# A change to a kernel

A Trainium2 kernel in raw Bass. Each change is traced through the code before it is run; then its result is given, and at the end why.

## The inputs

From the reference program:

~~~python
D_MODEL = 1024
BATCH = 1
SEQ = 128
DEPTH = 1
DEC_BATCH = 1
DEC_SEQ = 512
PAST_LEN = 128
F32 = jnp.float32
GRID_W = 64
D_MIX = 512
A_HEADS = 8
A_HD = 64
A_LORA_W = 64
A_LORA_A = 64
A_LORA_G = 128
B_HEADS = 8
B_HD = 64
WIN_R = 8
WIN_C = 16
C_GROUP = 16
C_GROUPS = D_MIX // C_GROUP
C_STATE = 64
N_EXPERTS = 64
TOP_K = 8
N_GROUPS = 8
TOPK_GROUPS = 4
D_EXPERT = 128
D_SHARED = 128
ROUTED_SCALE = 2.5
LN_EPS = 1e-5
GN_EPS = 64e-5
NEG = -1e30
Q_BLOCK = 128
DN_ALPHA = (2 * DEPTH) ** 0.25
DN_BETA = (8 * DEPTH) ** -0.25
A_COLS = 3 * D_MIX + 2 * A_LORA_W + 2 * A_LORA_A + A_LORA_G
IN_COLS = A_COLS + 3 * D_MIX + D_MIX + 3 * D_MODEL
kernel_name = 'hybrid_rwkv7_natten_s5_moe_diffusion_step'
~~~

The reference program's inputs, by name, type and shape:

~~~text
x_prompt: float32 [1, 128, 1024]
x_sample: float32 [1, 512, 1024]
c: float32 [1, 1024]
cache_na_k: float32 [1, 1, 8, 128, 64]
cache_na_v: float32 [1, 1, 8, 128, 64]
state_rwkv: float32 [1, 1, 2, 8, 64, 64]
state_s5_re: float32 [1, 1, 2, 32, 64]
state_s5_im: float32 [1, 1, 2, 32, 64]
c_ctx: float32 [1024]
w_ada: float32 [1, 1024, 6144]
b_ada: float32 [1, 6144]
w_in: float32 [1, 1024, 7040]
rwkv_mu: float32 [1, 1920]
rwkv_w0: float32 [1, 2, 512]
rwkv_w2: float32 [1, 2, 64, 512]
rwkv_a0: float32 [1, 2, 512]
rwkv_a2: float32 [1, 2, 64, 512]
rwkv_g2: float32 [1, 128, 512]
rwkv_kk: float32 [1, 512]
rwkv_ka: float32 [1, 512]
rwkv_rk: float32 [1, 512]
rwkv_gn_g: float32 [1, 512]
rwkv_gn_b: float32 [1, 512]
na_rpb: float32 [1, 8, 15, 31]
s5_a_re: float32 [1, 2, 32, 64]
s5_a_im: float32 [1, 2, 32, 64]
s5_log_dt: float32 [1, 2, 32]
s5_b_re: float32 [1, 32, 64, 16]
s5_b_im: float32 [1, 32, 64, 16]
s5_c_re: float32 [1, 32, 16, 64]
s5_c_im: float32 [1, 32, 16, 64]
s5_d: float32 [1, 512]
s5_w_glu: float32 [1, 512, 512]
s5_b_glu: float32 [1, 512]
w_branch: float32 [1, 3, 512, 1024]
w_out: float32 [1, 1024, 1024]
ln1_g: float32 [1, 1024]
ln1_b: float32 [1, 1024]
router_w: float32 [1, 1024, 64]
router_bias: float32 [1, 64]
exp_w_gate: float32 [1, 64, 1024, 128]
exp_w_up: float32 [1, 64, 1024, 128]
exp_w_down: float32 [1, 64, 128, 1024]
sh_w_gate: float32 [1, 1024, 128]
sh_w_up: float32 [1, 1024, 128]
sh_w_down: float32 [1, 128, 1024]
ln2_g: float32 [1, 1024]
ln2_b: float32 [1, 1024]
~~~

## The kernel

This version passes the check below. Parts that the changes do not touch are left out, as marked.

~~~python
import itertools
from contextlib import ExitStack
import concourse.bass as bass
from concourse import mybir
from concourse.alu_op_type import AluOpType as ALU
F32 = mybir.dt.float32
F32R = mybir.dt.float32r
I32 = mybir.dt.int32
U32 = mybir.dt.uint32
ACT = mybir.ActivationFunctionType
AX = mybir.AxisListType
ds = bass.ds
P = 128
D = 1024
KT = D // P
TS, TP = 512, 128
N = TS + TP
NT = N // P
MIX = 512
MT = MIX // P
HEADS, HD = 8, 64
ACOLS = 3 * MIX + 2 * 64 + 2 * 64 + 128
RT = ACOLS // P
QCOL, KCOL, VCOL, UCOL, GCOL = ACOLS, ACOLS + MIX, ACOLS + 2 * MIX, ACOLS + 3 * MIX, ACOLS + 4 * MIX
# ... lines 25 to 62 left out
        eng.wait_ge(sem, v)
G_N, G_CH, G_ST = 32, 16, 64
GP = G_N // 2
CH = 8
NCS, NCP = TS // CH, TP // CH
NC = NCS + NCP
TWO_PI_HI, TWO_PI_LO = 6.28125, 0.0019353071795864769
ROUND = 12582912.0
R_T, K_T, V_T, LW_T, LA_T, LG_T = 0, MT, 2 * MT, 3 * MT, 3 * MT + 1, 3 * MT + 2
LEVELS = 7
U_R, U_KK, U_SIG, U_KD, U_BD = 0, 1, 2, 4, 6
# ... lines 74 to 84 stand in the diff
LORA_TAU = {21: (0, 1, 2), 22: (3, 4, 5), 23: (6, 7, 8), 24: (9, 10, 11), 25: (12, 13), 26: (14, 15)}
KP_TAU = {RT + 1 + q: q for q in range(MT)}
VT_TAU = {21 + t: t for t in range(NT)}
ST_TAU = 17
def s5_powers(pw, sign, d):
    step = 1 if d == 0 else -1
    return [pw[:, c, ::step, sign, d].rearrange("p e j -> p j e").unsqueeze(3).to_broadcast([P, GP, CH, G_CH]) for c in range(2)]
def s5_cmul(eng, link, out_re, out_im, xr, xi, yr, yi, t, negate_im=False):
    eng.tensor_tensor(out_re, xr, yr, ALU.mult)
    link(eng.tensor_tensor(t, xi, yi, ALU.mult))
    yield
# ... lines 96 to 99 left out
    yield
    if negate_im:
        link(eng.scalar_tensor_tensor(out_im, out_im, -1.0, t, ALU.mult, ALU.subtract))
    else:
        link(eng.tensor_tensor(out_im, out_im, t, ALU.add))
    yield
def front_phase(nc, m, a):
    with ExitStack() as ctx:
        def sb(name, shape, dt=F32):
            return ctx.enter_context(nc.sbuf_tensor(name, shape, dt))
        def pb(name, shape):
            return ctx.enter_context(nc.psum_tensor(name, shape, F32))
        zr = sb("zr", [P, RT, ZW])
        w_ada = zr[:].rearrange("p t c -> p (t c)")[:, 0:2 * KT * 512].rearrange("p (b k n) -> p b k n", b=2, k=KT)
        hT = m.hT
        w_in = sb("w_in_sb", [P, 4, KT, P])
        ad = sb("w_ad_sb", [P, 2, KT // 2, 2 * P])
        zst = sb("z_st", [P, 2, N])
        nb, zs = sb("rw_nb", [P, 2, ZW - 2]), sb("rw_zs", [P, 2, ZW - 2])
        prow = nb[0:NPCOL, 0, 0:P]
        blk = sb("rw_blk", [P, P])
        tx, ty = sb("rw_tx", [P, P], I32), sb("rw_ty", [P, P], I32)
        mu2, ka1 = sb("rw_mu2", [P, 2, RT]), sb("rw_ka1", [P, MT])
        ps_s, ps_p = pb("ps_s", [P, 2, 512]), pb("ps_p", [P, 2, 512])
        ps_ad = pb("ps_ad", [P, 512])
        px = [pb(f"ps_x{i}", [P, 512]) for i in range(3)]
        s_in = sb("rw_sin", [HD, 2, HEADS, HD])
        s5c = ctx.enter_context(ExitStack())
        def s5b(name, shape):
            return s5c.enter_context(nc.sbuf_tensor(name, shape, F32))
        atd = s5b("s5_at", [P, 2, GP, CH, G_CH])
        vtd = s5b("s5_vt", [P, 2, GP, CH, G_CH])
        tmp_d, tmp_p = s5b("s5_tmpd", [P, GP, CH, G_CH]), s5b("s5_tmpp", [P, GP, CH, G_CH])
        pt = tmp_d[:].rearrange("p j t h -> p (j t h)")[:, 0:512].rearrange("p (a i c d j) -> p a i c d j", a=2, i=4, c=2, d=2)
        xs = s5b("s5_xs", [P, NT * D])
        x_sb = xs[:].rearrange("p (t d) -> p t d", t=NT)
        tt = xs[:, 0:G_N * P].rearrange("p (g q) -> p g q", g=G_N)
        at_more = s5b("s5_atx", [P, 2, 512])
        at_st = [xs[:, G_N * P + b * 512:G_N * P + (b + 1) * 512] for b in range(2)] + [at_more[:, b] for b in range(2)]
        rows = s5b("s5_rows", [P, P])
        crow = s5b("s5_crow", [P, 2, 2, P])
        dt_row, dt = s5b("s5_dt_row", [P, 2, GP, 2]), s5b("s5_dt", [P, 2, GP])
        w = s5b("s5_w", [P, 16, 2, GP])
        pw = s5b("s5_pw", [P, 2, CH, 2, 2, GP])
        b_sb, bb = s5b("s5_b", [P, 2, GP, G_CH]), s5b("s5_bb", [P, 2, 2, GP, G_CH])
        c_sb = s5b("s5_c", [P, 2, GP, G_CH])
        msk, tm2 = s5b("s5_msk", [P, 2, CH, G_CH]), s5b("s5_tm2", [P, 4, P])
        s5c.close()
        kk = sb("rw_kk", [P, MT, N])
        sq, rn = sb("rw_sq", [P, 2, N]), sb("rw_rn", [P, 2, N])
        w2, a2 = sb("rw_w2", [P, MIX]), sb("rw_a2", [P, MIX])
        sg, bds = sb("rw_sg", [P, 4, N]), sb("rw_bd", [P, 2, N])
        vts = sb("rw_vt", [P, 2, MIX])
        lgs = sb("rw_lg", [P, N])
        vst = sb("zv_st", [P, 2, MIX])
        kp_sb = sb("kp_sb", [P, MIX])
        adr = zst[0:2, :, 0:512]
# ... lines 157 to 162 stand in the diff
         m.s_z_out1, m.s_pad, m.s_mu, m.s_nb, m.s_zs, m.s_sh, m.s_kp_mm, m.s_kp, m.s_kp_out, m.s_v_mm, m.s_v_sb, m.s_v_out0,
         m.s_v_out1, m.s_nv_out, m.s_cm, m.s_cm_mm, m.s_cmT, m.s_cm_out, m.s_late, m.s_part, m.s_adr, m.s_adt, m.s_cc, m.s_cc_mm, m.s_ht2) = sems(
            nc, m, "s_c s_x s_b0 s_b1 s_w0 s_w1 s_w2 s_w3 s_a0 s_a1 s_ident s_pcol_mm s_pcol s_silu s_ada s_mod s_xt_mm s_ht "
            "s_z_mm s_z_act s_z_dve s_ad_mm s_z_out0 s_z_out1 s_pad s_mu s_nb s_zs s_sh s_kp_mm s_kp s_kp_out s_v_mm "
            "s_v_sb s_v_out0 s_v_out1 s_nv_out s_cm s_cm_mm s_cmT s_cm_out s_late s_part s_adr s_adt s_cc s_cc_mm s_ht2")
        (m.s_p5, m.s_p5c, m.s_d5, m.s_p5b, m.s_p5_mm, m.s_c5_mm, m.s_pc, m.s_csb, m.s_dt, m.s_sin, m.s_exps, m.s_dve5,
         m.s_pl5, m.s_bb, m.s_msk0, m.s_msk, m.s_vt, m.s_at, m.s_at_mm, m.s_at_sb, m.s_at_o0, m.s_at_o1, m.s_at_o2, m.s_at_o3, m.s_t_mm, m.s_tm,
         m.s_t_sb, m.s_vt_out, m.s_tt_out) = sems(
            nc, m, "s_p5 s_p5c s_d5 s_p5b s_p5_mm s_c5_mm s_pc s_csb s_dt s_sin s_exps s_dve5 s_pl5 s_bb s_msk0 s_msk s_vt "
            "s_at s_at_mm s_at_sb s_at_o0 s_at_o1 s_at_o2 s_at_o3 s_t_mm s_tm s_t_sb s_vt_out s_tt_out")
        (m.r_w, m.r_st, m.r_pool, m.r_blk, m.r_lev, m.r_st_mm, m.r_sm, m.r_act, m.r_kk, m.r_sq, m.r_n_mm, m.r_rt, m.r_dve,
         m.r_kkn, m.r_lora, m.r_mm, m.r_sg, m.r_bd, m.r_kd, m.r_v_mm, m.r_v_sb, m.r_v_o0, m.r_v_o1, m.r_o0, m.r_o1, m.r_o2,
         m.r_o3, m.r_bo0, m.r_bo1, m.r_spill, m.r_km) = sems(
            nc, m, "r_w r_st r_pool r_blk r_lev r_st_mm r_sm r_act r_kk r_sq r_n_mm r_rt r_dve r_kkn r_lora r_mm r_sg r_bd r_kd "
            "r_v_mm r_v_sb r_v_o0 r_v_o1 r_o0 r_o1 r_o2 r_o3 r_bo0 r_bo1 r_spill r_km")
        land_b, land_w, land_a = [m.s_b0, m.s_b1], [m.s_w0, m.s_w1, m.s_w2, m.s_w3], [m.s_a0, m.s_a1]
        z_out, v_out, at_out = [m.s_z_out0, m.s_z_out1], [m.s_v_out0, m.s_v_out1], [m.s_at_o0, m.s_at_o1, m.s_at_o2, m.s_at_o3]
        vt_out, sg_out, bd_out = [m.r_v_o0, m.r_v_o1], [m.r_o0, m.r_o1, m.r_o2, m.r_o3], [m.r_bo0, m.r_bo1]
        w_ada_t = a["w_ada"].rearrange("(k p) n -> p k n", p=P)
# ... lines 182 to 187 stand in the diff
            return kind, f, d
        def overlay_free(eng):
            eng.wait_ge(m.s_tt_out, 16)
            eng.wait_ge(m.s_vt_out, 64)
            for n in range(4):
                eng.wait_ge(at_out[n], 16 * 4)
        def last_z_out(tau):
            return 16 * ((tau - RT) // 2 + 1)
        def out_lora(sp, n):
            kind, f, d = lora(n)
            if kind == 0:
# ... lines 199 to 205 left out
        with nc.Block() as block:
            @block.sync
            def _(sp):
                def tile_in(i):
                    if i < NZ:
# ... lines 211 to 222 left out
                        sp.wait_ge(m.s_ada, j - 1)
                    sp.dma_start(w_ada[:, j % 2], w_ada_t[:, :, ts512(j)]).then_inc(land_b[j % 2], 16)
                    for t in ((), (0, 1), (2,), (3, 4))[j]:
                        x_in(t)
                for i in range(4):
                    tile_in(i)
                sp.dma_start(s_in[:], a["state_rwkv"].rearrange("d h v k -> v d h k")).then_inc(m.r_st, 16)
                for j in range(2):
                    ada_in(j)
                for tau in range(NZ):
                    for n in LORA_TAU.get(tau - 1, ()):
# ... lines 234 to 240 stand in the diff
                    if tau - 1 in AT_TAU:
                        d, j4 = AT_TAU[tau - 1]
                        for c in range(2):
                            n = 8 * d + 2 * j4 + c
                            sp.wait_ge(m.s_at_sb, n + 1)
                            sp.dma_start(m.at_dram[c, d, :, 512 * j4:512 * j4 + 512], at_st[n % 4]).then_inc(at_out[n % 4], 16)
                    if tau == 5 or tau == 13:
                        d = tau // 10
                        sp.wait_ge(m.s_vt, d + 1)
                        for c in range(2):
                            sp.dma_start(m.vt_dram[c, d], vtd[:, c].rearrange("p j t h -> p (j t h)")).then_inc(m.s_vt_out, 16)
# ... lines 252 to 260 left out
                    if tau == 18:
                        sp.wait_ge(m.s_sh, RT)
                        sp.dma_start(m.u_dram[U_R], zr[:, R_T:R_T + MT, 0:N]).then_inc(m.r_spill, 16)
                    if tau == 22:
                        sp.wait_ge(m.r_kkn, MT)
                        sp.dma_start(m.u_dram[U_KK], kk[:]).then_inc(m.r_spill, 16)
                        sp.wait_ge(m.r_lora, 2)
                        sp.dma_start(m.lg_dram, lgs[:]).then_inc(m.r_spill, 16)
                    if tau - 1 in VT_TAU:
                        t = VT_TAU[tau - 1]
                        sp.wait_ge(m.r_v_sb, t + 1)
                        sp.dma_start(m.vtok_dram[t], vts[:, t % 2]).then_inc(vt_out[t % 2], 16)
# ... lines 273 to 282 stand in the diff
                    for j in LATE_TAU.get(NZ + t, ()):
                        if j + 2 < ADA_LATE:
                            sp.wait_ge(m.s_late, j + 1)
                            ada_in(j + 2)
                    sp.wait_ge(m.s_v_sb, t + 1)
                    sp.dma_start(m.zv_dram[t], vst[:, t % 2]).then_inc(v_out[t % 2], 16)
                sp.dma_start(a["new_v"].rearrange("h t d -> t h d"),
                             vst[:, (NT - 1) % 2].rearrange("p (h d) -> p h d", h=HEADS)).then_inc(m.s_nv_out, 16)
                sp.wait_ge(m.s_kp, 1)
# ... lines 292 to 299 stand in the diff
                sp.wait_ge(vt_out[1], 16 * (NT // 2))
                for r in range(4):
                    sp.wait_ge(sg_out[r], 16 * 4)
                for r in range(2):
                    sp.wait_ge(bd_out[r], 16 * 4)
                sp.wait_ge(m.r_spill, 48)
                sp.wait_ge(m.s_nv_out, 16)
                sp.wait_ge(m.s_kp_out, 16)
                sp.wait_ge(m.s_cm_out, 16)
            @block.gpsimd
            def _(pool):
# ... lines 311 to 320 left out
                for c, name in enumerate(("s5_b_re", "s5_b_im")):
                    for e in range(2):
                        pool.dma_start(b_sb[e * G_ST:(e + 1) * G_ST, c],
                                       a[name].rearrange("(j e) p h -> e p j h", e=2)[e]).then_inc(m.s_p5b, 16)
                for c, name in enumerate(("s5_c_re", "s5_c_im")):
                    for j in range(GP):
                        pool.dma_start(crow[(j % 8) * G_CH:(j % 8 + 1) * G_CH, c, j // 8, :].rearrange("h (e p) -> h e p", e=2),
                                       a[name][2 * j:2 * j + 2].rearrange("e h p -> h e p")).then_inc(m.s_p5c, 16)
                G.memset(msk[:], 1.0).then_inc(m.s_msk0, 1)
                pool.wait_ge(m.s_msk0, 1)
                G.affine_select(out=msk[:, 0], in_=msk[:, 0], compare_op=ALU.is_ge, fill=0.0, base=15,
                                pattern=[[16, CH], [0, G_CH]], channel_multiplier=-1)
                G.affine_select(out=msk[:, 1], in_=msk[:, 1], compare_op=ALU.is_ge, fill=0.0, base=0,
                                pattern=[[-16, CH], [0, G_CH]], channel_multiplier=1).then_inc(m.s_msk, 1)
# ... lines 335 to 350 left out
                def table(d):
                    dn = s5_powers(pw, 1, d)
                    b = [bb[:, r, d].unsqueeze(2).to_broadcast([P, GP, CH, G_CH]) for r in range(2)]
# ... lines 354 to 356 left out
                for tau in range(1, RT + 1):
                    pool.wait_ge(m.s_z_act, tau)
                    pool.wait_ge(m.s_z_dve, tau)
# ... lines 360 to 375 left out
            def _(pe):
                mm, turn = nc.tensor.matmul, nc.tensor.transpose
                def z_tile(tau):
                    r, b = tau % 4, tau % 2
                    pe.wait_ge(land_w[r], 16 * (tau // 4 + 1))
                    if tau >= 2:
                        pe.wait_ge(m.s_z_act, tau - 1)
                        pe.wait_ge(m.s_z_dve, tau - 1)
                    for k in range(KT):
                        if tau == 0:
                            pe.wait_ge(m.s_ht, k + 1)
                        mm(ps_s[:, b, :], w_in[:, r, k, :], hT[:, k, 0:TS], start=(k == 0), stop=(k == KT - 1))
# ... lines 388 to 391 left out
                    for k in range(KT):
                        last = mm(ps_p[:, b, 0:TP], w_in[:, r, k, :], hT[:, k, TS:N], start=(k == 0), stop=(k == KT - 1))
# ... lines 394 to 487 left out
                for tau in range(NZ):
# ... lines 489 to 515 left out
                    if tau in KP_TAU:
                        q = KP_TAU[tau]
                        pe.wait_ge(m.s_z_dve, tau)
                        if q == 0:
                            pe.wait_ge(m.s_at_sb, 16)
                        turn(px[2][:, q * P:(q + 1) * P], zst[:, (tau - 1) % 2, TS:N], m.ident[:]).then_inc(m.s_kp_mm, 1)
# ... lines 522 to 531 left out
                for i in range(NZ, NZ + NV):
                    pe.wait_ge(land_w[i % 4], 16 * (i // 4 + 1))
                for t in range(NT):
                    if t < 2:
                        pe.wait_ge(m.s_z_act, NZ)
                    else:
                        pe.wait_ge(m.s_v_sb, t - 1)
                    for k in range(KT):
                        last = mm(ps_s[:, t % 2, :].rearrange("p (r c) -> p r c", r=4), hT[:, k, t * P:(t + 1) * P], w_in[:, :, k, :],
                                  start=(k == 0), stop=(k == KT - 1))
                    last.then_inc(m.s_v_mm, 1)
                    ada_late(NZ + t - 1)
# ... lines 544 to 547 left out
            def _(act):
# ... lines 549 to 566 left out
                act.wait_ge(m.s_sin, 1)
                A(w[:, 4], w[:, 0], ACT.Exp)
                A(w[:, 5], w[:, 0], ACT.Exp, scale=-1.0)
                A(w[:, 6], w[:, 2], ACT.Sin)
                A(w[:, 7], w[:, 3], ACT.Sin).then_inc(m.s_exps, 1)
                for j in range(2, 4):
                    ada_evict(j)
                act.wait_ge(m.s_mod, 1)
                for k in range(KT):
                    act.wait_ge(m.s_xt_mm, k + 1)
                    A(hT[:, k, 0:TS], px[k % 2][:], ACT.Identity, scale=m.modT[:, 1, k, 0:1],
# ... lines 578 to 584 stand in the diff
                    if tau == 0:
                        act.wait_ge(m.s_pad, 1)
                    A(z_parts(tau)[0], ps_s[:, tau % 2, :], ACT.Identity).then_inc(m.s_z_act, 1)
                def at_evict(n):
                    act.wait_ge(m.s_at_mm, n + 1)
                    if n >= 4:
                        act.wait_ge(at_out[n % 4], 16 * (n // 4))
                    if n == 0:
                        act.wait_ge(m.s_xt_mm, KT)
                    A(at_st[n % 4], px[2][:], ACT.Identity).then_inc(m.s_at_sb, 1)
                def squared(f):
# ... lines 596 to 614 left out
                for tau in range(NZ):
# ... lines 616 to 618 left out
                    if 1 <= tau <= RT:
                        act.wait_ge(m.s_z_act, tau)
                        act.wait_ge(m.s_z_dve, tau)
# ... lines 622 to 630 left out
                    if tau == ST_TAU:
                        act.wait_ge(m.s_sh, RT)
# ... lines 633 to 660 left out
            def _(dve):
# ... lines 662 to 668 left out
                V.tensor_scalar(mu2[:, 0], m.pcol[:, mu0:mu0 + RT], -1.0, 1.0, ALU.mult, ALU.add)
                V.tensor_scalar(mu2[:, 1], m.pcol[:, mu0:mu0 + RT], 0.5, None, ALU.mult)
# ... lines 671 to 707 left out
                V.tensor_copy(a8[:, 0, :, 0], pw[:, 0, CH - 1, 0])
                V.tensor_copy(a8[:, 0, :, 1], pw[:, 0, CH - 1, 0])
                V.tensor_scalar(a8[:, 1, :, 0], pw[:, 1, CH - 1, 0], -1.0, None, ALU.mult)
                V.tensor_copy(a8[:, 1, :, 1], pw[:, 1, CH - 1, 0])
# ... lines 712 to 725 left out
                for d in range(2):
                    g = [w[:, r, d].unsqueeze(2).to_broadcast([P, GP, G_CH]) for r in (10, 12)]
                    for _ in s5_cmul(V, link, bb[:, 0, d], bb[:, 1, d], b_sb[:, 0], b_sb[:, 1], g[0], g[1], tmp_d[:, :, 0]):
# ... lines 729 to 736 left out
                for k in range(KT):
                    dve.wait_ge(m.s_xt_mm, k + 1)
                    o = px[2][:, 0:P] if k % 2 == 0 else ps_p[:, 1, 0:P]
                    V.tensor_scalar(hT[:, k, TS:N], o, m.modT[:, 1, k, 1:2], m.modT[:, 0, k, 1:2], ALU.mult, ALU.add).then_inc(m.s_ht2, 1)
                for c0, c1 in ((0, ZS), (ZS + TS, ZP), (ZP + TP, ZW)):
                    last = V.memset(zr[:, 0:RT, c0:c1], 0.0)
                last.then_inc(m.s_pad, 1)
                def table(d):
                    up = s5_powers(pw, 0, d)
                    c = [c_sb[:, r].unsqueeze(2).to_broadcast([P, GP, CH, G_CH]) for r in range(2)]
                    yield from s5_cmul(V, link, vtd[:, 0], vtd[:, 1], c[0], c[1], up[0], up[1], tmp_d[:], True)
                first, second = table(0), table(1)
                dve.wait_ge(m.r_blk, 1)
                llink = Chain(dve, m.r_lev)
                llink(V.tensor_tensor(tx[:], tx[:], ty[:], ALU.bitwise_xor))
                def level(j):
                    llink(V.tensor_single_scalar(ty[:], tx[:], j, ALU.logical_shift_right))
                    llink(V.tensor_scalar(m.lev[:, 0, j], ty[:], 1.0, -1.0 if j == 0 else 1.0, ALU.is_equal, ALU.mult))
                    V.tensor_tensor(m.lev[:, 1, j], m.lev[:, 0, j], m.smask[:, 1], ALU.mult)
# ... lines 756 to 762 stand in the diff
                    V.tensor_copy(z_parts(tau)[1], ps_p[:, tau % 2, 0:TP]).then_inc(m.s_z_dve, 1)
                def shift(i):
                    t = ZA[i]
                    dve.wait_ge(m.s_nb, i + 1)
                    dve.wait_ge(m.s_zs, i + 1)
                    V.scalar_tensor_tensor(zr[:, t, 0:TS], nb[:, i % 2, 0:TS], mu2[:, 1, t:t + 1], zs[:, i % 2, 0:TS],
                                           ALU.mult, ALU.add)
                    V.scalar_tensor_tensor(zr[:, t, TS:N], nb[:, i % 2, ZP - 1:ZP - 1 + TP], mu2[:, 1, t:t + 1],
                                           zs[:, i % 2, ZP - 1:ZP - 1 + TP], ALU.mult, ALU.add).then_inc(m.s_sh, 1)
                def masked(d, j4):
                    i = 4 * d + j4
                    mk = msk[:, d].rearrange("p t h -> p (t h)").unsqueeze(1).to_broadcast([P, 4, P])
# ... lines 775 to 779 left out
                    for e in range(2):
# ... lines 781 to 784 left out
                        else:
                            dve.wait_ge(m.s_t_sb, 2 * i + e)
                            link(V.tensor_tensor(tm2[:], x, mk, ALU.mult))
                            V.tensor_tensor(o, o, tm2[:], ALU.add).then_inc(m.s_t_sb, 1)
# ... lines 789 to 827 left out
                for tau in range(NZ):
# ... lines 829 to 831 left out
                    if 2 <= tau < RT + 2:
# ... lines 833 to 837 left out
                    if 1 <= tau <= 4:
                        if tau == 1:
                            dve.wait_ge(m.s_c5_mm, 1)
                            V.tensor_copy(c_sb[:], px[2][:].rearrange("p (c j h) -> p c j h", c=2, h=G_CH)).then_inc(m.s_csb, 1)
# ... lines 842 to 863 left out
                for n in LORA_TAU[NZ - 1]:
                    keys(n)
                for t in range(NT):
                    sum_rows(NZ + t)
                dve.wait_ge(m.s_ad_mm, ADA_LATE // 2)
                V.tensor_tensor(cm[:].rearrange("p (j c) -> p j c", c=2), ps_ad[:, 32:96].rearrange("p (j c) -> p j c", c=2),
                                m.pcol[:, b0 + 16:b0 + 48].unsqueeze(2).to_broadcast([P, ADA_LATE, 2]), ALU.add).then_inc(m.s_cm, 1)
                dve.wait_ge(m.s_cm_mm, 1)
                V.tensor_copy(cmT[:], px[0][0:64, 0:P]).then_inc(m.s_cmT, 1)
        nc.all_engine_barrier()
def s5_scan(nc, m, a):
    NSL = 2 * NC
    with ExitStack() as ctx:
# ... lines 877 to 890 stand in the diff
        ps_u = pb("ps_5u", [P, 2, 4, P])
        ps_z = pb("ps_5z", [P, 4, 4, P])
        u_sb = sb("s5_u", [P, G_N, NC])
        ut = sb("s5_ut", [P, MT, P * CH])
        ps_g = pb("ps_5g", [P, 2, 512])
        zz = sb("s5_zz", [P, 2, GP, NSL])
        x = sb("s5_x", [P, 2, GP, NSL])
        xw = sb("s5_xw", [P, 3, 2, 2, GP])
# ... lines 899 to 915 stand in the diff
                for c in range(2):
                    for d in range(2):
                        sp.dma_start(vt[:, c, d].rearrange("p j t h -> p (j t h)"), m.vt_dram[c, d]).then_inc(m.s_lt, 16)
                for t in range(GT_S5):
                    sp.wait_ge(m.g5_mm, t + 1)
                    gate_weights(nc, m, a, sp, t + GATE_RING)
                    sp.wait_ge(m.g5_sg, t + 1)
                    sp.dma_start(m.g_dram[t], gs[:, t % 2]).then_inc(g5_out[t % 2], 16)
                for b in range(2):
# ... lines 925 to 931 stand in the diff
                    for q in range(4):
                        last = nc.tensor.transpose(ps_u[0:NC, n % 2, q, :], yc[:, n // 2, 4 * (n % 2) + q:N:CH], m.ident[:])
                    last.then_inc(m.s_ut_mm, 1)
                pe.wait_ge(m.s_ut_sb, 8)
                for n in range(8):
                    if n >= 2:
                        pe.wait_ge(m.s_u_sb, n - 1)
                    for q in range(4):
                        g = 4 * n + q
                        last = nc.tensor.transpose(ps_u[:, n % 2, q, 0:NC], ut[0:NC, g // 8, (g % 8) * P:(g % 8 + 1) * P],
# ... lines 942 to 950 stand in the diff
                        for e in range(2):
                            last = nc.tensor.matmul(ps_z[e * G_ST:(e + 1) * G_ST, n % 4, j, 0:NC],
                                                    atT[:, c, d, 4 * j4 + j, e * G_ST:(e + 1) * G_ST],
                                                    u_sb[:, 2 * (4 * j4 + j) + e, :], start=True, stop=True)
                    last.then_inc(m.s_zz_mm, 1)
                for t in range(GT_S5):
                    o = ps_gate[t % 2]
                    pe.wait_ge(m.g_land[t % GATE_RING], 16 * (t // GATE_RING + 1))
                    if t >= 2:
                        pe.wait_ge(m.g5_sg, t - 1)
                    for k in range(KT):
                        w = m.g_w[:, t % GATE_RING, k, :]
                        nc.tensor.matmul(o[:, 0, :], w, m.hT[:, k, 0:TS], start=(k == 0), stop=(k == KT - 1))
                        last = nc.tensor.matmul(o[:, 1, 0:TP], w, m.hT[:, k, TS:N], start=(k == 0), stop=(k == KT - 1))
                    last.then_inc(m.g5_mm, 1)
            @block.scalar
            def _(act):
                for n in range(8):
                    act.wait_ge(m.s_ut_mm, n + 1)
                    by_group = ut[0:NC, n // 2].rearrange("c (g s h) -> c s g h", g=8, s=CH)[:, 4 * (n % 2):4 * (n % 2) + 4]
                    nc.scalar.activation(by_group, ps_u[0:NC, n % 2].rearrange("c s (g h) -> c s g h", g=8),
                                         ACT.Identity).then_inc(m.s_ut_sb, 1)
                for n in range(8):
                    act.wait_ge(m.s_u_mm, n + 1)
                    nc.scalar.activation(u_sb[:, 4 * n:4 * n + 4, :], ps_u[:, n % 2, :, 0:NC], ACT.Identity).then_inc(m.s_u_sb, 1)
                for n in range(16):
                    c, d, j4 = n // 8, n // 4 % 2, n % 4
                    act.wait_ge(m.s_zz_mm, n + 1)
                    nc.scalar.activation(zz[:, c, 4 * j4:4 * j4 + 4, d * NC:(d + 1) * NC], ps_z[:, n % 4, :, 0:NC],
                                         ACT.Identity).then_inc(m.s_zz_sb, 1)
# ... lines 981 to 988 left out
            def _(dve):
# ... lines 990 to 993 left out
                V.memset(two(x, NCS, NSL - 1), 0.0).then_inc(m.s_x5, 1)
                dve.wait_ge(m.s_x5, 1)
                dve.wait_ge(m.s_zz_sb, 16)
                def step(n, s0, s1, o):
                    V.tensor_tensor(xw[:, 0], two(x, s0, s1), two(zz, s0, s1), ALU.add).then_inc(m.s_x5, 1)
                    dve.wait_ge(m.s_x5, n + 1)
                    V.tensor_tensor(xw[:, 1], xw[:, 0], a8[:, 0], ALU.mult)
                    V.tensor_tensor(xw[:, 2], xw[:, 0, :, ::-1], a8[:, 1], ALU.mult).then_inc(m.s_x5, 1)
                    dve.wait_ge(m.s_x5, n + 2)
                    V.tensor_tensor(o, xw[:, 1], xw[:, 2], ALU.add).then_inc(m.s_x5, 1)
                    dve.wait_ge(m.s_x5, n + 3)
# ... lines 1005 to 1012 left out
        flat = atT[:].rearrange("p c d j q -> p (c d j q)")
        y_f = flat[:, G_N * NC:G_N * NC + MT * N].rearrange("p (k n) -> p k n", k=MT)
        glu_w = flat[:, 5120:5120 + MT * MIX].rearrange("p (k n) -> p k n", k=MT)
        def by_token(j4, e):
            return ut[0:NC, j4].rearrange("c (t g h) -> c g t h", t=CH, g=8)[:, e:8:2]
        def y_out(j4, e):
            return ps_z[0:NC, 2 * (j4 % 2) + e].rearrange("c g (t h) -> c g t h", t=CH)
        with nc.Block() as block:
            @block.sync
            def _(sp):
                sp.dma_start(glu_w, a["s5_w_glu"].rearrange("(k p) n -> p k n", p=P)).then_inc(m.s_glu_w, 16)
                sp.wait_ge(m.s_yc5, MT)
                sp.dma_start(m.y_dram[2], yc[:]).then_inc(m.s_sp5, 16)
# ... lines 1026 to 1033 left out
            def _(pe):
                nc.tensor.transpose(ps_g[0:G_ST, 0, 0:P], fin[:].rearrange("p c d j -> p (c d j)"), m.ident[:]).then_inc(m.s_fin_mm, 1)
                pe.wait_ge(m.s_lt, 80)
                def outputs(j4):
                    if j4 >= 2:
                        pe.wait_ge(m.s_y5_sb, j4 - 1)
# ... lines 1040 to 1044 left out
                    for j in range(4):
                        for d in range(2):
                            for c in range(2):
                                for e in range(2):
                                    pr = slice(e * G_ST, (e + 1) * G_ST)
                                    last = nc.tensor.matmul(ps_z[0:NC, 2 * (j4 % 2) + e, j, :], x[pr, c, 4 * j4 + j, d * NC:(d + 1) * NC],
                                                            vt[pr, c, d, 4 * j4 + j].rearrange("p t h -> p (t h)"), start=False,
                                                            stop=(j == 3 and d == 1 and c == 1))
                                    if j == 3 and d == 1 and c == 1:
                                        last.then_inc(m.s_y5_mm, 1)
                def turned(f):
                    pe.wait_ge(m.s_y5_sb, f + 1)
                    pe.wait_ge(m.s_wt_sb, f + 1)
                    if f:
                        pe.wait_ge(m.s_f5_sb, 2 * f)
                    for t in range(CH):
                        last = nc.tensor.transpose(ps_u[:, t // 4, t % 4, 0:NC], ut[0:NC, f, t * P:(t + 1) * P],
                                                   m.ident[0:NC, 0:NC])
                    last.then_inc(m.s_f5_mm, 1)
# ... lines 1064 to 1069 left out
                pe.wait_ge(m.s_ge5, MT)
                pe.wait_ge(m.s_fin_sb, 1)
                for f in range(MT):
                    if f:
                        pe.wait_ge(m.s_glu_sb, f)
# ... lines 1075 to 1078 left out
                    last.then_inc(m.s_glu_mm, 1)
            @block.vector
            def _(dve):
# ... lines 1082 to 1084 left out
                def evict(j4):
                    dve.wait_ge(m.s_y5_mm, 2 * j4 + 2)
                    V.tensor_copy(by_token(j4, 0), y_out(j4, 0)).then_inc(m.s_y5_sb, 1)
                def features(f):
                    dve.wait_ge(m.s_f5_mm, f + 1)
                    for b in range(2):
                        o = y_f[:, f].rearrange("p (c t) -> p t c", t=CH)[:, 4 * b:4 * b + 4]
                        u = yc[:, f].rearrange("p (c t) -> p t c", t=CH)[:, 4 * b:4 * b + 4]
# ... lines 1093 to 1095 left out
                        V.tensor_tensor(o, o, ps_u[:, b, :, 0:NC], ALU.add).then_inc(m.s_f5_sb, 1)
# ... lines 1097 to 1101 left out
                for f in range(MT):
                    dve.wait_ge(m.s_glu_sb, f + 1)
                    V.tensor_tensor(yc[:, f], yc[:, f], y_f[:, f], ALU.mult).then_inc(m.s_yc5, 1)
            @block.scalar
            def _(act):
                def evict(j4):
                    act.wait_ge(m.s_y5_mm, 2 * j4 + 2)
                    nc.scalar.activation(by_token(j4, 1), y_out(j4, 1), ACT.Identity).then_inc(m.s_wt_sb, 1)
                def gelu(f):
                    act.wait_ge(m.s_f5_sb, 2 * f + 2)
                    nc.scalar.activation(y_f[:, f], y_f[:, f], ACT.Gelu_apprx_tanh).then_inc(m.s_ge5, 1)
# ... lines 1113 to 1120 left out
                for f in range(MT):
                    act.wait_ge(m.s_glu_mm, f + 1)
                    nc.scalar.activation(yc[:, f, 0:TS], ps_g[:, 0, :], ACT.Sigmoid, bias=m.pcol[:, b0 + f:b0 + f + 1])
                    nc.scalar.activation(yc[:, f, TS:N], ps_g[:, 1, 0:TP], ACT.Sigmoid,
                                         bias=m.pcol[:, b0 + f:b0 + f + 1]).then_inc(m.s_glu_sb, 1)
GT = 3 * D // P
GT_S5 = 8
GATE_RING = 3
def gate_weights(nc, m, a, eng, t):
    eng.dma_start(m.g_w[:, t % GATE_RING], a["w_in_t"][:, :, GCOL + t * P:GCOL + (t + 1) * P]).then_inc(m.g_land[t % GATE_RING], 16)
FILL_START = "GGGGAGGGGA"
FILL_GRAM, FILL_LAST, FILL_TURNED, FILL_MID, FILL_LEVEL = "GA", "G", "AG", "GA", "A"
FILL_RHS, FILL_SOLVE, FILL_STATE, FILL_NEXT = "G", "G", "GA", "GA"
def rwkv_phase(nc, m, a):
    with ExitStack() as ctx:
        def sb(name, shape):
            return ctx.enter_context(nc.sbuf_tensor(name, shape, F32))
        m.vt = sb("vt", [P, NT, MIX])
        m.yo = sb("yo", [P, NT, MIX])
        m.lg = sb("lg", [P, N])
        rwkv_units(nc, m, a)
        rwkv_finish(nc, m, a)
class Lane:
    def __init__(self, attn, gate):
        self.turn = {"A": attn, "G": gate}
    def __call__(self, pattern):
        for x in pattern:
            next(self.turn[x], None)
    def rest(self):
        self("AG" * (2 * NT))
def gate_lane(nc, m, a, ctx):
    hT, w, land, WR = m.hT, m.g_w, m.g_land, GATE_RING
# ... lines 1153 to 1176 left out
    def pe_lane(pe):
        for t in range(GT_S5, GT):
# ... lines 1179 to 1181 left out
            for ks in PIECES:
                for k in ks:
                    nc.tensor.matmul(ps_s[:], w[:, t % WR, k, :], hT[:, k, 0:TS], start=(k == 0), stop=(k == KT - 1))
                    last = nc.tensor.matmul(ps_p[:, 0:TP], w[:, t % WR, k, :], hT[:, k, TS:N], start=(k == 0), stop=(k == KT - 1))
# ... lines 1186 to 1200 left out
def attention_lane(nc, m, a, ctx):
# ... lines 1202 to 1204 left out
    def sb(name, shape):
        return ctx.enter_context(nc.sbuf_tensor(name, shape, F32))
    y_tok = sb("at_y", [P, NT, MIX])
# ... lines 1208 to 1216 left out
    turn_sb = [p_sb[:, 0:MIX].rearrange("p (q c) -> p q c", q=MT), pT[:, 0:MIX].rearrange("p (q c) -> p q c", q=MT)]
    ps_x, ps_y = (ctx.enter_context(nc.psum_tensor(x, [P, 512], F32)) for x in ("ps_ax", "ps_ay"))
    rpb_dram = nc.dram_tensor("rpb_dram", [HEADS * NDR, 127], F32)
# ... lines 1220 to 1229 left out
    def pair_in(eng, q):
# ... lines 1231 to 1233 left out
        eng.dma_start(zq[:, b], m.z_dram[q]).then_inc(land[b], 16)
        eng.dma_start(zk[:, b], m.z_dram[MT + q]).then_inc(land[b], 16)
# ... lines 1236 to 1409 left out
def rwkv_units(nc, m, a):
# ... lines 1411 to 1413 left out
    with ExitStack() as ctx:
        def sb(name, shape):
            return ctx.enter_context(nc.sbuf_tensor(name, shape, F32))
# ... lines 1417 to 1427 left out
        ktok, btok = sb("rc_ktok", [P, MIX]), sb("rc_btok", [P, MIX])
# ... lines 1429 to 1454 left out
        def vh(n, h):
            return m.vt[:, chunk(n), h * HD:(h + 1) * HD]
        with nc.Block() as block:
            @block.sync
            def _(sp):
# ... lines 1460 to 1470 left out
                sp.dma_start(m.vt[:], m.vtok_dram.rearrange("t p c -> p t c")).then_inc(m.c_vt, 16)
# ... lines 1472 to 1834 left out
def rwkv_finish(nc, m, a):
    with ExitStack() as ctx:
        def sb(name, shape):
            return ctx.enter_context(nc.sbuf_tensor(name, shape, F32))
        ya = sb("rf_ya", [P, MT, N])
        g2 = sb("rf_g2", [P, MIX])
        gg_ = sb("rf_gng", [P, MIX])
        gb = sb("rf_gnb", [P, MIX])
# ... lines 1843 to 1849 left out
        with nc.Block() as block:
# ... lines 1851 to 1880 left out
            def _(pool):
                for t in range(NT):
                    if t >= 2:
                        pool.wait_ge(m.f_y, t - 1)
                    nc.gpsimd.tensor_tensor(bv[:, t % 2], m.vt[:, t].rearrange("p (h v) -> p h v", h=HEADS),
# ... lines 1886 to 1912 left out
def merge_phase(nc, m, a):
# ... lines 1914 to 1918 left out
    with ExitStack() as c2:
# ... lines 1920 to 1926 left out
        w = h2_flat[:, 0:4 * MIX].rearrange("p (r k c) -> p r k c", r=4, k=MT)
        gs = h2_flat[:, 4 * MIX:4 * MIX + 4 * N].rearrange("p (r n) -> p r n", r=4)
# ... lines 1929 to 2042 left out
        def sb(name, shape, dt=F32):
            return ctx.enter_context(nc.sbuf_tensor(name, shape, dt))
# ... lines 2045 to 2055 left out
        before, ones = sb("ro_before", [P, P]), sb("ro_ones", [P, P])
# ... lines 2057 to 2334 left out
        def sb(name, shape, dt=F32):
            return ctx.enter_context(nc.sbuf_tensor(name, shape, dt))
# ... lines 2337 to 2501 left out
        def sb(name, shape, dt=F32):
            return ctx.enter_context(nc.sbuf_tensor(name, shape, dt))
# ... lines 2504 to 2581 left out
                    V.tensor_tensor(x, x, ps[:, t % 2], ALU.add).then_inc(m.e_sum, 1)
                    dve.wait_ge(m.e_sum, t + 1)
                    link(V.tensor_tensor(x, x, g2[:, c], ALU.mult))
                    link(V.scalar_tensor_tensor(x, m.x1[:, t], ALPHA, x, ALU.mult, ALU.add))
                    norm_stats(V, dve, link, m, x, st[:, t], mv[:, t], m.e_sqv, m.e_sq, t)
                    V.tensor_scalar(x, x, mv[:, t, 0:1], mv[:, t, 3:4], ALU.subtract, ALU.mult).then_inc(m.e_nrm, 1)
STOP_AFTER = None
def build(nc, a):
    m = Mem()
    a["w_in_t"] = a["w_in"].rearrange("(k p) n -> p k n", p=P)
    m.mods_dram = nc.dram_tensor("mods_dram", [2, 6 * D], F32).ap()
    m.h2_dram = nc.dram_tensor("h2_dram", [N, D], F32).ap()
# ... lines 2594 to 2600 stand in the diff
    m.vtok_dram = nc.dram_tensor("vtok_dram", [NT, P, MIX], F32).ap()
    m.lg_dram = nc.dram_tensor("lg_dram", [P, N], F32).ap()
    m.zv_dram = nc.dram_tensor("zv_dram", [NT, P, MIX], F32).ap()
    m.y_dram = nc.dram_tensor("y_dram", [3, P, MT, N], F32).ap()
    with ExitStack() as ctx:
        m.phase_sems = []
        def sb(stack, name, shape):
            return stack.enter_context(nc.sbuf_tensor(name, shape, F32))
        m.ident = sb(ctx, "ident", [P, P])
        m.pcol = sb(ctx, "pcol", [P, NPCOL])
        m.modT = sb(ctx, "modT", [P, 2, KT, 2])
        m.c_silu = sb(ctx, "c_silu", [P, KT, 2])
        with ExitStack() as mixer:
            m.pc = sb(mixer, "s5_pc", [P, 4, 2, GP])
            m.a8 = sb(mixer, "s5_a8", [P, 2, 2, 2, GP])
            m.lev = sb(mixer, "lev", [P, 2, LEVELS, P])
            m.smask, m.imask = sb(mixer, "smask", [P, 2, P]), sb(mixer, "imask", [P, 2, P])
            m.st, m.rkh = sb(mixer, "st", [P, 2, MT, HD]), sb(mixer, "rkh", [P, MT, 2])
            m.bon, m.neghalf = sb(mixer, "bon", [P, NT, HEADS]), sb(mixer, "neghalf", [P, HEADS])
            m.hT = sb(mixer, "hT", [P, KT, N])
            front_phase(nc, m, a)
            clear_sems(nc, m)
            m.g_w = sb(mixer, "gt_w", [P, GATE_RING, KT, P])
            m.g_land = [nc.alloc_semaphore(f"g_land{r}") for r in range(GATE_RING)]
            s5_scan(nc, m, a)
            clear_sems(nc, m)
            rwkv_phase(nc, m, a)
        with ExitStack() as tail:
            m.x1 = sb(tail, "x1", [P, NT, D])
            m.mT = sb(tail, "mT", [P, D // P, N])
            m.h2T = sb(tail, "h2T", [P, KT, N])
            m.acc = sb(tail, "acc", [P, NT, D])
            m.gj = sb(tail, "gj", [P, NT, TOPK])
            m.slot, m.gates = sb(tail, "ro_slot", [P, NT, E_N]), sb(tail, "ro_gates", [P, NT, E_N])
# ... lines 2635 to 2651 left out
_INS = {
# ... lines 2653 to 2655 left out
    "rwkv_mu": (ACOLS,), "rwkv_w0": (2, MIX), "rwkv_w2": (128, MIX), "rwkv_a0": (2, MIX), "rwkv_a2": (128, MIX),
    "rwkv_g2": (128, MIX), "rwkv_kk": (MIX,), "rwkv_ka": (MIX,), "rwkv_rk": (MIX,), "rwkv_gn_g": (MIX,),
    "rwkv_gn_b": (MIX,), "na_rpb": (HEADS * NDR, NDC), "s5_a_re": (2, 32, 64), "s5_a_im": (2, 32, 64),
    "s5_log_dt": (2, 32), "s5_b_re": (32, 64, 16), "s5_b_im": (32, 64, 16), "s5_c_re": (32, 16, 64),
    "s5_c_im": (32, 16, 64), "s5_d": (MIX,), "s5_w_glu": (MIX, MIX), "s5_b_glu": (MIX,), "w_branch": (3, MIX, D),
# ... lines 2661 to 2669 left out
def kernel(**inputs):
# ... lines 2671 to 2675 left out
    for name, shape in _INS.items():
        arrays["in_" + name] = np.ascontiguousarray(inputs[name]).reshape(shape)
        a[name] = nc.dram_tensor("in_" + name, shape, F32, kind="ExternalInput").ap()
    for name, shape in _OUTS.items():
        a[name] = nc.dram_tensor("out_" + name, shape, F32, kind="ExternalOutput").ap()
# ... lines 2681 to 2683 left out
~~~

## The check

Each version is built for the chip and then run in the instruction-level simulator with its race detector on. The run must end, and the outputs must be finite and agree with the reference within bounds. A version can fail by a data race, a semaphore race, a deadlock, NaN or inf, wrong values, a read of memory that it has not written, or a refusal by the build. The simulator fills memory that was never written with NaN and refuses most reads of bytes that still belong to an earlier tile.

## Change 1, to the kernel above

~~~diff
--- before.py
+++ after.py
@@ -74,11 +74,13 @@
 ZA = [K_T, K_T + 1, K_T + 2, K_T + 3, LW_T, LA_T, LG_T, V_T, V_T + 1, V_T + 2, V_T + 3, R_T, R_T + 1, R_T + 2, R_T + 3]
 ZCOLS = ([t * P for t in ZA] + [KCOL + q * P for q in range(MT)] + [QCOL + q * P for q in range(MT)]
          + [UCOL + q * P for q in range(MT)])
-ZSLOT = [MT + q for q in range(MT)] + [q for q in range(MT)] + [2 * MT + q for q in range(MT)]
+ZSLOT = [MT + q for q in range(MT)] + [q for q in range(MT)]
 NZ, NV = len(ZCOLS), MT
+NST = NZ - MT
 ADA_LATE = 4 * KT
 LATE_TAU = {6: 1, 7: 2, 8: 2, 13: 2, 14: 2, 15: 2, 16: 2, 18: 2, 21: 2, 22: 2, 23: 2, 24: 2, 26: 1, 27: 2, 28: 2, 29: 2, 30: 2}
 PART_UNDER = 5184
+YC_UNDER = 1288
 LATE_TAU = dict(zip(LATE_TAU, (range(e - n, e) for n, e in zip(LATE_TAU.values(), itertools.accumulate(LATE_TAU.values())))))
 AT_TAU = {5: (0, 0), 6: (0, 1), 7: (0, 2), 8: (0, 3), 13: (1, 0), 14: (1, 1), 15: (1, 2), 16: (1, 3)}
 NORM_TAU = {19: (0, 1), 20: (2, 3)}
@@ -157,6 +159,8 @@
         cm, cmT = sb("ad_cm", [P, 64]), sb("ad_cmT", [64, P])
         sb("ad_under", [P, PART_UNDER])
         part = sb("ad_part", [P, 2, 2, 2 * P])
+        sb("yc_under", [P, YC_UNDER])
+        yc = sb("yc_in", [P, MT, N])
         pc, a8 = m.pc, m.a8
         (m.s_c, m.s_x, m.s_b0, m.s_b1, m.s_w0, m.s_w1, m.s_w2, m.s_w3, m.s_a0, m.s_a1, m.s_ident, m.s_pcol_mm, m.s_pcol,
          m.s_silu, m.s_ada, m.s_mod, m.s_xt_mm, m.s_ht, m.s_z_mm, m.s_z_act, m.s_z_dve, m.s_ad_mm, m.s_z_out0,
@@ -182,6 +186,8 @@
         def z_parts(tau):
             if tau < RT:
                 return zr[:, ZA[tau], ZS:ZS + TS], zr[:, ZA[tau], ZP:ZP + TP]
+            if tau >= NST:
+                return yc[:, tau - NST, 0:TS], yc[:, tau - NST, TS:N]
             return zst[:, tau % 2, 0:TS], zst[:, tau % 2, TS:N]
         def lora(n):
             kind, f, d = n // 8, n // 2 % MT, n % 2
@@ -234,7 +240,7 @@
                         out_lora(sp, n)
                     sp.wait_ge(m.s_z_mm, tau + 1)
                     tile_in(tau + 4)
-                    if tau > RT:
+                    if RT < tau <= NST:
                         sp.wait_ge(m.s_z_act, tau)
                         sp.wait_ge(m.s_z_dve, tau)
                         sp.dma_start(m.z_dram[ZSLOT[tau - 1 - RT]], zst[:, (tau - 1) % 2]).then_inc(z_out[(tau - 1) % 2], 16)
@@ -273,10 +279,6 @@
                     for j in LATE_TAU.get(tau, ()):
                         sp.wait_ge(m.s_late, j + 1)
                         ada_in(j + 2)
-                tau = NZ
-                sp.wait_ge(m.s_z_act, tau)
-                sp.wait_ge(m.s_z_dve, tau)
-                sp.dma_start(m.z_dram[ZSLOT[tau - 1 - RT]], zst[:, (tau - 1) % 2]).then_inc(z_out[(tau - 1) % 2], 16)
                 for n in LORA_TAU[NZ - 1]:
                     out_lora(sp, n)
                 for t in range(NT):
@@ -292,8 +294,8 @@
                 sp.dma_start(a["new_k"].rearrange("h t d -> t h d"), kp_sb[:].rearrange("p (h d) -> p h d", h=HEADS)).then_inc(m.s_kp_out, 16)
                 sp.wait_ge(m.s_cmT, 1)
                 sp.dma_start(m.mods_dram.rearrange("c (j i) -> j c i", i=P)[2 * KT:6 * KT], cmT[:]).then_inc(m.s_cm_out, 16)
-                sp.wait_ge(z_out[0], 16 * (NZ - RT) // 2)
-                sp.wait_ge(z_out[1], 16 * (NZ - RT) // 2)
+                sp.wait_ge(z_out[0], 16 * (NST - RT) // 2)
+                sp.wait_ge(z_out[1], 16 * (NST - RT) // 2)
                 sp.wait_ge(v_out[0], 16 * ((NT + 1) // 2))
                 sp.wait_ge(v_out[1], 16 * (NT // 2))
                 sp.wait_ge(vt_out[0], 16 * ((NT + 1) // 2))
@@ -578,7 +580,7 @@
                       bias=m.modT[:, 0, k, 0:1]).then_inc(m.s_ht, 1)
                 def z_evict(tau):
                     act.wait_ge(m.s_z_mm, tau + 1)
-                    if tau >= RT + 2:
+                    if RT + 2 <= tau < NST:
                         act.wait_ge(z_out[tau % 2], last_z_out(tau - 2))
                         if RT <= tau - 2 < RT + MT:
                             act.wait_ge(m.s_kp_mm, tau - 2 - RT + 1)
@@ -756,7 +758,7 @@
                     llink(V.tensor_tensor(m.lev[:, 0, j], m.lev[:, 0, j], m.smask[:, 0], ALU.mult))
                 def z_evict(tau):
                     dve.wait_ge(m.s_z_mm, tau + 1)
-                    if tau >= RT + 2:
+                    if RT + 2 <= tau < NST:
                         dve.wait_ge(z_out[tau % 2], last_z_out(tau - 2))
                         if RT <= tau - 2 < RT + MT:
                             dve.wait_ge(m.s_kp_mm, tau - 2 - RT + 1)
@@ -877,14 +879,13 @@
         def sb(name, shape):
             return ctx.enter_context(nc.sbuf_tensor(name, shape, F32))
         pc, a8 = m.pc, m.a8
-        yc = sb("yc", [P, MT, N])
         atT = sb("s5_atT", [P, 2, 2, GP, P])
         tt_sb = sb("s5_ttl", [P, G_N, P])
         vt = sb("s5_vta", [P, 2, 2, GP, CH, G_CH])
-        (m.s_lu, m.s_la, m.s_lt, m.s_u_mm, m.s_u_sb, m.s_zz_mm, m.s_zz_sb, m.s_x5, m.s_y5_mm, m.s_y5_sb, m.s_f5_mm, m.s_f5_sb,
+        (m.s_la0, m.s_la1, m.s_la2, m.s_la3, m.s_lt, m.s_u_mm, m.s_u_sb, m.s_zz_mm, m.s_zz_sb, m.s_x5, m.s_y5_mm, m.s_y5_sb, m.s_f5_mm, m.s_f5_sb,
          m.s_ge5, m.s_glu_mm, m.s_glu_sb, m.s_glu_w, m.s_out5, m.s_fin_mm, m.s_fin_sb, m.s_du5, m.s_sp5, m.s_yc5, m.s_ut_mm,
          m.s_ut_sb, m.s_wt_sb) = sems(
-            nc, m, "s_lu s_la s_lt s_u_mm s_u_sb s_zz_mm s_zz_sb s_x5 s_y5_mm s_y5_sb s_f5_mm s_f5_sb s_ge5 s_glu_mm s_glu_sb "
+            nc, m, "s_la0 s_la1 s_la2 s_la3 s_lt s_u_mm s_u_sb s_zz_mm s_zz_sb s_x5 s_y5_mm s_y5_sb s_f5_mm s_f5_sb s_ge5 s_glu_mm s_glu_sb "
             "s_glu_w s_out5 s_fin_mm s_fin_sb s_du5 s_sp5 s_yc5 s_ut_mm s_ut_sb s_wt_sb")
         def pb(name, shape):
             return ctx.enter_context(nc.psum_tensor(name, shape, F32))
@@ -899,17 +900,17 @@
         fin = sb("s5_fin", [P, 2, 2, GP])
         finT = zz[0:G_ST, 0, 0, 0:P]
         gs = sb("s5_gs", [P, 2, N])
+        yc = sb("yc", [P, MT, N])
         (m.g5_mm, m.g5_sg, m.g5_o0, m.g5_o1) = sems(nc, m, "g5_mm g5_sg g5_o0 g5_o1")
         g5_out = [m.g5_o0, m.g5_o1]
+        at_land = [m.s_la0, m.s_la1, m.s_la2, m.s_la3]
         ps_gate = [ps_g, ps_u[:].rearrange("p b q c -> p b (q c)")]
         with nc.Block() as block:
             @block.sync
             def _(sp):
-                for q in range(MT):
-                    sp.dma_start(yc[:, q], m.z_dram[2 * MT + q]).then_inc(m.s_lu, 16)
                 for c in range(2):
                     for d in range(2):
-                        sp.dma_start(atT[:, c, d].rearrange("p j q -> p (j q)"), m.at_dram[c, d]).then_inc(m.s_la, 16)
+                        sp.dma_start(atT[:, c, d].rearrange("p j q -> p (j q)"), m.at_dram[c, d]).then_inc(at_land[2 * c + d], 16)
                 for t in range(GATE_RING):
                     gate_weights(nc, m, a, sp, t)
                 sp.dma_start(tt_sb[:].rearrange("p g q -> p (g q)"), m.tt_dram).then_inc(m.s_lt, 16)
@@ -925,7 +926,6 @@
                     sp.wait_ge(g5_out[b], 16 * (GT_S5 // 2))
             @block.tensor
             def _(pe):
-                pe.wait_ge(m.s_lu, 16 * MT)
                 for n in range(8):
                     if n >= 2:
                         pe.wait_ge(m.s_ut_sb, n - 1)
@@ -942,9 +942,10 @@
                                                    m.ident[0:NC, 0:NC])
                     last.then_inc(m.s_u_mm, 1)
                 pe.wait_ge(m.s_u_sb, 8)
-                pe.wait_ge(m.s_la, 64)
                 for n in range(16):
                     c, d, j4 = n // 8, n // 4 % 2, n % 4
+                    if j4 == 0:
+                        pe.wait_ge(at_land[2 * c + d], 16)
                     if n >= 4:
                         pe.wait_ge(m.s_zz_sb, n - 3)
                     for j in range(4):
@@ -2594,7 +2595,7 @@
     m.yj_dram = nc.dram_tensor("yj_dram", [N * TOPK, D], F32).ap()
     m.u_dram = nc.dram_tensor("u_dram", [8, P, MT, N], F32).ap()
     m.g_dram = nc.dram_tensor("g_dram", [GT, P, N], F32).ap()
-    m.z_dram = nc.dram_tensor("z_dram", [3 * MT, P, N], F32).ap()
+    m.z_dram = nc.dram_tensor("z_dram", [2 * MT, P, N], F32).ap()
     m.at_dram = nc.dram_tensor("at_dram", [2, 2, P, GP * P], F32).ap()
     m.vt_dram = nc.dram_tensor("vt_dram", [2, 2, P, GP * P], F32).ap()
     m.tt_dram = nc.dram_tensor("tt_dram", [P, G_N * P], F32).ap()
~~~

### Trace

1. The hunks in order.
   - Constants: `ZSLOT` drops to 8 entries, and `NST = NZ - MT` and `YC_UNDER = 1288` are new.
   - Front buffers: `yc_under` and `yc_in` are added.
   - `z_parts`: a tile with `tau >= NST` goes to `yc_in`.
   - SP loop: the `z_dram` store is limited to `RT < tau <= NST`, and the last store after the loop is removed.
   - SP end: the `z_out` totals use `NST`.
   - ACT and DVE `z_evict`: the slot waits are limited to `tau < NST`.
   - `s5_scan`: `yc` moves from first to last; `s_lu` and `s_la` give way to `s_la0..3`; the loads of `yc` and their wait are removed; the wait for `atT` is split by block.
   - `z_dram` shrinks to 8 tiles.

2. Tile counts. `ACOLS` = 1536+128+128+128 = 1920, so `RT` = 15. `NZ` = 15+12 = 27 and `NST` = 23. Tau 15..18 are K, 19..22 are Q, and 23..26 are U, landing in `yc_in` slices 0..3. Those are the columns that slots 8..11 of `z_dram` held.

3. Stores. At SP tau 16 the store takes `ZSLOT[0]` = 4 from `zst[:, 1]`. At tau 20 it takes `ZSLOT[4]` = 0. At tau 23 it takes `ZSLOT[7]` = 3 from `zst[:, 0]`. Tau 24..26 store nothing. The sources are tiles 15..22, four per parity, so each `z_out` ends at 64. The final wait is `16 * (NST - RT) // 2` = 64, which matches. The highest slot is 7, inside `2 * MT` = 8, and `pair_in` reads `q` and `MT + q`, at most 7.

4. Slot waits. Evict 17 waits for `last_z_out(15)` = 16, and evict 22 waits for `last_z_out(20)` = 16*3 = 48, the third store of parity 0 (tiles 16, 18, 20). Evicts 23..26 write `yc_in` once each and have no earlier slot user. The `s_kp_mm` wait inside the branch applied only to `tau - 2` in 15..18, so to tau 17..20, and those still take the branch. `adr` is a view of `zst` whose users are left out; nothing printed there waits for more than 64 on `z_out`.

5. PSUM. Does removing the SP wait for tile 26 expose `ps_s` or `ps_p`? The PE waits `s_z_act` and `s_z_dve` at `tau - 1` for each reused bank, and the first two V tiles wait `pe.wait_ge(m.s_z_act, NZ)` for `ps_s`. Both engines still increment on every tile. Closed.

6. Does `yc` in the scan cover the bytes of `yc_in`? Nobody writes `yc` by that name before the first transpose, so this is the central question. Scan offsets in floats, from where the front starts: `g_w` 3072, `atT` 8192, `tt_sb` 4096, `vt` 8192, `u_sb` 32*80 = 2560, `ut` 4096, `zz` 5120, `x` 5120, `xw` 192, `fin` 64, `gs` 1280. The sum is 41984, so `yc` is 41984..44544.

7. The front side. `ZW` is left out; `shift` reads `nb[0:TS]` and `nb[ZP-1:]`, which fits `ZS` = 1, two middle pads and `ZW` = 644. With starts rounded to 32 bytes: `zr` 9664, `w_in` 4096, `ad` 2048, `zst` 1280, `nb` and `zs` 2*1288, `blk` 128, `tx`/`ty` 256, `mu2` 32, `ka1` 8, `s_in` 1024, total 21112. After `s5c.close()`: `kk` 2560, `sq`/`rn` 2560, `w2`/`a2` 1024, `sg` 2560, `bds` 1280, `vts` 1024, `lgs` 640, `vst` 1024, `kp_sb` 512, `cm` 64, `cmT` 128 (it is `[64, P]`, 128 floats per partition), total 13376. Then 5184, `part` 1024 and 1288 give 20872. 21112 + 20872 = 41984, equal to step 6. `ZW` and the rounding are inferred, but the exact agreement supports them. Both tensors are `[P, MT, N]`, so each slice lands on its own slice.

8. Which buffers of the closed s5 stack lie under `yc_in`, relative 20872..23432? The stack runs `pw` 19680..20704, `b_sb` to 21216, `bb` to 22240, `c_sb` to 22752, `msk` to 23008, `tm2` to 23520. So `yc_in` covers most of `b_sb`, all of `bb`, `c_sb` and `msk`, and part of `tm2`. `pw` is untouched. Total space does not grow, since 23432 is below the old stack's 23520. The scan is unchanged in sum, as `yc` only moved.

9. Are those readers finished before evict 23? `at_evict` work ends with `AT_TAU` 16, so the Pool products from `bb` precede it through the PE. `masked`, which reads `msk` and `tm2`, feeds `tt`; its calls are left out, but `overlay_free` waits `s_tt_out`, `s_vt_out` and all four `at_out`, and `kk` and `sq` serve `NORM_TAU` 19. The matmul of tile 23 also waits for both evictions of tile 21, which puts DVE work through iteration 20 behind it. The order reaches ACT through `s_z_mm`. The call site of `overlay_free` is not printed; no printed reader comes later.

10. Does something overwrite `yc_in` between tau 26 and the scan? `part`, `vst`, `kp_sb` and `cmT` lie below it. In the scan `gs` ends at 41984, and `g_w` lies at 0..3072. The first write to `yc` there follows the transposes.

11. Ordering of the new read. `nc.tensor.transpose(ps_u[0:NC, ...], yc[...])` has no wait now. ACT and DVE write in the front's block, and `nc.all_engine_barrier()` stands after it, with `clear_sems` next. The producers are compute engines, so no DMA receipt is outstanding. fp32 SBUF operands are legal for the PE read and for both evictions.

12. Could the simulator refuse the read because the bytes were written through `yc_in`? The stated rule concerns bytes that still belong to an earlier tile. Here the earlier raw allocation has been closed, its bytes are written, and `yc` now covers them exactly. The Trainium skill does not say how allocation ownership is tracked, so this remains the main uncertainty.

13. `atT` loads. Each `at_land[2 * c + d]` gets one increment of 16. PE steps n = 0, 4, 8, 12 have `j4` = 0 and (c, d) = (0,0), (0,1), (1,0), (1,1), waiting for exactly the block that n..n+3 read. One semaphore per load at its full 16 avoids the mixed-completion hazard that the Trainium skill's DMA page describes. Later, `glu_w` and `y_f` overlay `atT` in the second block, after PE has waited on all four. `s_lt` still totals 16 + 64 = 80, matching `pe.wait_ge(m.s_lt, 80)`.

14. Weighing. Counts, indices, banks and semaphores close. The riskiest access is the first transpose of `yc`, closed by the equal offset 41984 and the all-engine barrier. What stays open is the inferred `ZW` and the simulator's view of a carried-over allocation. The forecast is a pass.

Verdict before the run: it passes the check (chance of passing: 77 in 100).

### Result

The version read memory that it had not written, or went out of bounds.

~~~text
RuntimeError: Attempt to read data for sbuf tensor yc (id: 77) accessed memory that's potentially conflicting with
  - yc_in (line 111, 
~~~

## Trying a fix

The message, cut after "line 111, ", names the reader `yc` (id 77) and the conflicting `yc_in`. Line 111 is the allocation in the `sb` helper of `front_phase`: line 109 before the change, plus two new constants. Tiles 23 to 26 are written through `yc_in`; the change removed the loads that wrote `yc`, so the scan reads `yc` without any write through that tensor. Step 12 raised this and took equal addresses as enough; they do not transfer ownership. The repair must read through the handle that wrote the bytes, with the range still reserved in the scan. Keeping that handle does both without a copy or more space. The front already uses handles such as `b_sb` after `s5c.close()`. No other printed scan tensor inherits bytes this way.

~~~diff
--- before.py
+++ after.py
@@ -161,5 +161,5 @@
         part = sb("ad_part", [P, 2, 2, 2 * P])
         sb("yc_under", [P, YC_UNDER])
-        yc = sb("yc_in", [P, MT, N])
+        yc = m.yc_in = sb("yc_in", [P, MT, N])
         pc, a8 = m.pc, m.a8
         (m.s_c, m.s_x, m.s_b0, m.s_b1, m.s_w0, m.s_w1, m.s_w2, m.s_w3, m.s_a0, m.s_a1, m.s_ident, m.s_pcol_mm, m.s_pcol,
@@ -901,5 +901,6 @@
         finT = zz[0:G_ST, 0, 0, 0:P]
         gs = sb("s5_gs", [P, 2, N])
-        yc = sb("yc", [P, MT, N])
+        sb("yc", [P, MT, N])
+        yc = m.yc_in
         (m.g5_mm, m.g5_sg, m.g5_o0, m.g5_o1) = sems(nc, m, "g5_mm g5_sg g5_o0 g5_o1")
         g5_out = [m.g5_o0, m.g5_o1]
~~~

Writer and reader now share one handle, while the unnamed `yc` allocation only holds the range, so the space total is unchanged. Steps 6 and 7 put both at 41984, so `gs` ends where `yc_in` starts. The risks are that inferred offset, use of the handle after the front's stack has closed, and an overlay user in left-out lines. The use of closed s5 buffers inside the front makes a pass likely. Chance of passing: 84 in 100.

The patched version passed the check.

The run confirms that reading through the handle that wrote the bytes satisfies the check; it was not run on a chip. With both starts at 41984, the program touches the same bytes as before, so the patch quiets the check and gives up nothing of the change. The offset, inferred in step 7, was not tested alone. "Keeping that handle does both" is false: `sb("yc", [P, MT, N])` reserves the range, an allocation named but unbound, not "unnamed".

## Why change 1 failed

The deciding rule is stated in the check: most reads of bytes that still belong to an earlier tile are refused. Closing the allocation and matching its address do not pass ownership on. Before the change, the loads from `z_dram` wrote the scan's own tensor, and `pe.wait_ge(m.s_lu, 16 * MT)` held the first transpose until they had landed.

By the recount the barrier orders the engines and the bytes are the same, so a chip would likely read the right values: checker only, not run. The start rests on an inferred `ZW` and padding.

The trace in hindsight. Step 12 went wrong. It asked the deciding question and then answered that "the earlier raw allocation has been closed, its bytes are written, and `yc` now covers them exactly". It assumed that a closed allocation gives up its bytes. The message shows that here they still counted as those of `yc_in`.

Step 6 had already noted that nobody writes `yc` by that name, but turned it into an address question. The deleted line `sp.dma_start(yc[:, q], m.z_dram[2 * MT + q])` was the printed sign that the read had lost its writer.

The sums of steps 6 to 8 recount correctly, and so do the semaphore totals of steps 3 and 13. Step 11 orders the engines but settles nothing about ownership. Step 14 carried step 12's assumption into the forecast. The patched version keeps the layout of those steps and changes the handle that reads.

To carry over. When a change hands data between phases by placing a new raw tensor at the address of a closed one, check that the bytes are written through the tensor that reads them; for most reads, equal offsets and a barrier do not satisfy this checker.
